# A change to a kernel

A Trainium2 kernel in raw Bass for eight cores. Each change is traced through the code before it is run; then its result is given, and at the end why.

## The inputs

From the reference program:

~~~python
D_MODEL = 1024
BATCH = 1
SEQ = 1024
DEPTH = 1
HY_WIDTH = 768
HY_ORDER = 2
HY_SHORT_CONV = 3
HY_EMB_DIM = 33
HY_FILTER_HIDDEN = 64
HY_FAST_DECAY = 0.3
HY_SLOW_DECAY = 1.5
HY_DECAY_TARGET = 1e-2
HY_MOD_SHIFT = 0.0
HEAD_DIM = 64
HEADS_PER_GROUP = 8
DILATED_GROUPS = ((128, 1), (512, 4), (2048, 16))
N_GROUPS = 3
AT_HEADS = N_GROUPS * HEADS_PER_GROUP
AT_QKV = AT_HEADS * HEAD_DIM
AT_WIDTH = HEADS_PER_GROUP * HEAD_DIM
BAND_BLOCK = 64
NORM_EPS = 1e-6
NEG_INF = -1e30
IN_COLS = 3 * HY_WIDTH + HY_WIDTH + 3 * AT_QKV + AT_WIDTH + 2 * D_MODEL
kernel_name = 'hybrid_hyena_dilated_attn_encoder_block'
_drawn_inputs = setup_inputs
def setup_inputs(seed: int = 0) -> dict:
    key = jax.random.key(seed)
    ks = jax.random.split(key, 20)
    f32 = jnp.float32
    def nrm(k, shape, scale):
        return jax.random.normal(k, shape, f32) * scale
    return {
        'x': nrm(ks[0], (BATCH, SEQ, D_MODEL), 1.0),
        'norm_g': 1.0 + nrm(ks[1], (DEPTH, D_MODEL), 0.05),
        'w_in': nrm(ks[2], (DEPTH, D_MODEL, IN_COLS), D_MODEL ** -0.5),
        'b_in': nrm(ks[3], (DEPTH, IN_COLS), 0.02),
        'conv_w': nrm(ks[4], (DEPTH, HY_SHORT_CONV, 3 * HY_WIDTH), HY_SHORT_CONV ** -0.5),
        'conv_b': nrm(ks[5], (DEPTH, 3 * HY_WIDTH), 0.02),
        'hf_w1': nrm(ks[6], (DEPTH, HY_EMB_DIM, HY_FILTER_HIDDEN), HY_EMB_DIM ** -0.5),
        'hf_b1': nrm(ks[7], (DEPTH, HY_FILTER_HIDDEN), 0.02),
        'hf_w2': nrm(ks[8], (DEPTH, HY_FILTER_HIDDEN, HY_FILTER_HIDDEN), HY_FILTER_HIDDEN ** -0.5),
        'hf_b2': nrm(ks[9], (DEPTH, HY_FILTER_HIDDEN), 0.02),
        'hf_w3': nrm(ks[10], (DEPTH, HY_FILTER_HIDDEN, HY_FILTER_HIDDEN), HY_FILTER_HIDDEN ** -0.5),
        'hf_b3': nrm(ks[11], (DEPTH, HY_FILTER_HIDDEN), 0.02),
        'hf_w4': nrm(ks[12], (DEPTH, HY_FILTER_HIDDEN, HY_ORDER * 2 * HY_WIDTH), 0.02),
        'hf_freq': 1.0 + nrm(ks[13], (DEPTH, HY_FILTER_HIDDEN), 0.05),
        'hy_skip': nrm(ks[14], (DEPTH, HY_ORDER, HY_WIDTH), 0.1),
        'q_norm_g': 1.0 + nrm(ks[15], (DEPTH, HEAD_DIM), 0.05),
        'k_norm_g': 1.0 + nrm(ks[16], (DEPTH, HEAD_DIM), 0.05),
        'w_hy_out': nrm(ks[17], (DEPTH, HY_WIDTH, D_MODEL), HY_WIDTH ** -0.5),
        'w_at_out': nrm(ks[18], (DEPTH, AT_WIDTH, D_MODEL), AT_WIDTH ** -0.5),
        'w_out': nrm(ks[19], (DEPTH, D_MODEL, D_MODEL), D_MODEL ** -0.5),
    }
def setup_inputs(seed=0):
    import zlib
    import numpy as np
    out = dict(_drawn_inputs(seed))
    spreads = {}
    factors = {'hf_b1': 4.566,
     'hf_b2': 4.061,
     'hf_b3': 3.887,
     'q_norm_g': 8.0,
     'k_norm_g': 8.0,
     'hf_freq': 2.681}
    for name, (base, spread) in spreads.items():
        noise = np.random.default_rng([zlib.crc32(name.encode()), seed]).standard_normal(out[name].shape)
        drawn = base * np.exp(spread * noise) if base else spread * noise
        out[name] = jnp.asarray(drawn.astype(out[name].dtype))
    for name, factor in factors.items():
        out[name] = (out[name] * factor).astype(out[name].dtype)
    return out
~~~

## The kernel

This version passes the check below. Parts that the changes do not touch are left out, as marked.

~~~python
from contextlib import ExitStack
import concourse.bass as bass
from concourse import mybir
F32 = mybir.dt.float32
F32R = mybir.dt.float32r
ACT = mybir.ActivationFunctionType
ALU = mybir.AluOpType
CORES = 8
P = 128
D = 1024
S = 1024
KT = D // P
HY = 768
HYT = HY // P
# ... lines 15 to 20 left out
COL_GATE_HY = 3 * HY
COL_QKV = 4 * HY
# ... lines 23 to 38 left out
CH = 128
CHUNKS = HY // CH
# ... lines 41 to 53 left out
class Panels:
# ... lines 55 to 66 left out
    def add_split(self, high, low):
        at = len(self.split)
        self.split.append(tuple(a.take(f"{self.name}_split{at}_{part}", [P, self.ELEMS], F32R)[:] for part, a in (("high", high), ("low", low))))
    def add_raw(self, arena):
        self.raw.append(arena.take(f"{self.name}_raw{len(self.raw)}", [P, self.ELEMS]))
    def load(self, eng, u, free=None):
        b = PANEL_RAWS[u]
        before = [n for n in range(u) if PANEL_RAWS[n] == b]
# ... lines 75 to 80 left out
    def high(self, act, u, free=None):
# ... lines 82 to 91 left out
class OutPanels:
    SLOT = (2, 0, 1, 2, 0, 1, 2, 3, 4)
    AT, HY, OUT = range(0, 2), range(2, 5), range(5, 9)
# ... lines 95 to 101 left out
    def load(self, eng, u):
# ... lines 103 to 105 left out
    def high(self, act, u):
# ... lines 107 to 120 left out
def normalise(nc, ps, keep, arena, over, io):
    xa, xb = keep["xa"], keep["xb"]
    sq, cols_in, cols_p, eps, panels = keep["sq"], keep["cols_in"], keep["cols_p"], keep["eps"], keep["panels"]
# ... lines 124 to 129 left out
    with ExitStack() as ctx:
# ... lines 131 to 135 left out
        bank = lambda t: ps[:, 2 * (t % 3):2 * (t % 3) + 2, :].rearrange("p a (k n) -> p (a k) n", n=P)
        with nc.Block() as block:
            @block.sync
            def _(sync):
# ... lines 140 to 143 left out
                for u in range(panels.n_raw):
                    panels.load(sync, u)
# ... lines 146 to 162 left out
            def _(act):
# ... lines 164 to 172 left out
                def high(t):
# ... lines 174 to 179 left out
                for t in range(KT):
# ... lines 181 to 183 left out
                    if t + 1 == KT:
                        panels.high(act, 0)
                    if t >= 1:
                        high(t - 1)
                high(KT - 1)
            @block.vector
            def _(dve):
# ... lines 191 to 193 left out
                def scale(t):
                    dve.wait_ge(rstd_done, t + 1)
                    dve.scalar_tensor_tensor(xt[:, t, :], xt[:, t, :], stat[:, 2, t:t + 1], gain[:], ALU.mult, ALU.mult).then_inc(scaled, 1)
# ... lines 197 to 217 left out
                dve.tensor_scalar(keep["q_gain"][:], keep["q_gain"][:], cols_p[:, ROW_QG:ROW_QG + 1], None, ALU.mult).then_inc(gains_ready, 1)
# ... lines 219 to 239 left out
def hyena_in(nc, ps, keep, arena, later, io, v_tok, x1_tok):
    xa, xb, xe, panels = keep["xa"], keep["xb"], keep["xe"], keep["panels"]
    ident, cols_in, cols_p, h_t, x2g = keep["sq"][:, 0, :], keep["cols_in"], keep["cols_p"], keep["h_t"], keep["x2g"]
# ... lines 243 to 255 left out
    with ExitStack() as ctx:
# ... lines 257 to 264 left out
        with nc.Block() as block:
            @block.sync
            def _(sync):
# ... lines 268 to 275 left out
                for u in range(panels.n_raw, SIDES // 2 + panels.n_raw):
                    panels.load(sync, u)
# ... lines 278 to 359 left out
            def _(act):
# ... lines 361 to 393 left out
                for n in range(SIDES):
                    if n % 2 == 0:
                        u = n // 2 + 1
                        panels.high(act, u, (proj_done, 2 * (u - 1)) if u >= 2 else None)
# ... lines 398 to 409 left out
            def _(dve):
                def taps(n, out, sources, count):
                    tap = [cols_p[:, n + 18 * j:n + 18 * j + 1] for j in range(3)]
                    shift = cols_p[:, ROW_CONV_B + n:ROW_CONV_B + n + 1]
                    dve.tensor_scalar(out, sources[0], tap[0], shift, ALU.mult, ALU.add).then_inc(conv_step, 1)
                    dve.wait_ge(conv_step, count + 1)
                    dve.scalar_tensor_tensor(out, sources[1], tap[1], out, ALU.mult, ALU.add).then_inc(conv_step, 1)
                    dve.wait_ge(conv_step, count + 2)
                    dve.scalar_tensor_tensor(out, sources[2], tap[2], out, ALU.mult, ALU.add).then_inc(conv_done, 1)
                def convolve(n):
# ... lines 420 to 424 left out
                    else:
# ... lines 426 to 429 left out
                        dve.tensor_tensor(before, before, mask[:], ALU.mult).then_inc(conv_step, 1)
                        dve.wait_ge(conv_step, 2 * FULL + 3 * i + 1)
                        taps(n, x2g[:, i, :], [z[:, n % 2, 1 + at:1 + at + P] for at in (LEFT, OWN, RIGHT)], 2 * FULL + 3 * i + 1)
                def mlp_layer(n):
# ... lines 434 to 441 left out
                    next_step(dve.tensor_scalar(arg_x[:], src, cols_p[:, ROW_HF + n:ROW_HF + n + 1], cols_p[:, ROW_HF + 3:ROW_HF + 4],
                                                ALU.add, ALU.mult))
                    next_step(dve.tensor_scalar(turns[:], arg_x[:], INV_2PI, ROUND, ALU.mult, ALU.add))
                    next_step(dve.tensor_scalar(turns[:], turns[:], -ROUND, None, ALU.add))
                    for part in TWO_PI:
                        next_step(dve.scalar_tensor_tensor(arg_x[:], turns[:], -part, arg_x[:], ALU.mult, ALU.add))
                    next_step(dve.tensor_scalar(arg_x[:], arg_x[:], PI_BELOW, -PI_BELOW, ALU.min, ALU.max))
                def scale_tile(i):
# ... lines 450 to 453 left out
                    for h in range(2):
                        x = xt[:, i % 2, 512 * h:512 * h + 512]
                        dve.scalar_tensor_tensor(x, x, stat[:, 2, i:i + 1], gain[h][:], ALU.mult, ALU.mult).then_inc(xe_by_dve, 1)
# ... lines 457 to 496 left out
def in_panels(w):
    out = [columns(w, first, 256) for first in range(0, 3 * HY, 256)]
# ... lines 499 to 502 left out
def own_inputs(nc, ps, keep, arena, later, io, mix):
    xa, xe, panels, ident, cols_p, eps = keep["xa"], keep["xe"], keep["panels"], keep["sq"][:, 0, :], keep["cols_p"], keep["eps"]
    k_t, q_t, val, x2g = keep["k_t"], keep["q_t"], keep["val"], keep["x2g"]
# ... lines 506 to 526 left out
        before = [n for n in range(at) if PANEL_SLOTS[U0 + n] == PANEL_SLOTS[U0 + at]]
# ... lines 528 to 564 left out
    with ExitStack() as ctx:
# ... lines 566 to 577 left out
        with nc.Block() as block:
            @block.sync
            def _(sync):
                for u in range(U0 + panels.n_raw, UNTIL):
                    panels.load(sync, u, (row_full, first_row[LAST_NATURAL + 1]))
# ... lines 583 to 633 left out
            def _(act):
                def split(u):
                    panels.high(act, u, free(u))
# ... lines 637 to 663 left out
            def _(dve):
# ... lines 665 to 687 left out
                def scale(i):
# ... lines 689 to 693 left out
                    dve.tensor_tensor(by_head, by_head, norm[0:w, r % RING, 2, :].unsqueeze(2).to_broadcast([w, HEADS, HD]), ALU.mult).then_inc(normed, 1)
                def turn(r):
                    kind, g = ROW_JOBS[rows[turned_rows[r]][0]]
                    if kind == "q":
                        dve.wait_ge(turned, r + 1)
                        dve.tensor_tensor(q_t[:, :, g, :], ps[:, TURN_BANK + r % 2, :].rearrange("p (a n) -> p a n", a=PAIRS),
                                          keep["q_gain"][:].unsqueeze(2).to_broadcast([P, PAIRS, P]), ALU.mult).then_inc(turn_kept, 1)
                    elif kind == "hy":
                        dve.wait_ge(turned, r + 1)
                        x = x2g[:, 2 * g:2 * g + 2, :]
                        dve.tensor_tensor(x, x, ps[:, TURN_BANK + r % 2, 0:2 * P].rearrange("p (a n) -> p a n", a=2), ALU.mult).then_inc(turn_kept, 1)
# ... lines 705 to 711 left out
class MixInputs:
    def __init__(self, ctx, nc, low, early, io, v_tok, x1_tok):
# ... lines 714 to 726 left out
        self.w4 = low.take("w4_all", [P, 2, HY])
# ... lines 728 to 731 left out
        self.inv_own2 = low.take("inv_own2", [P, 4, P])
# ... lines 733 to 737 left out
        self.own_rows = low.take("own_rows", [P, 4, P])
        self.zero = low.take("zero_taps", [P, 2, 2 * CH])
        assert at_w4 == early[0]
        self.w4z = Arena(nc, early[1], early[1] + 4 * Panels.ELEMS).take("w4_zero", [HD + 1, 2 * HY])
# ... lines 742 to 754 left out
        self.m_parts = [late.take(f"merged_{n}", [P, KT, P], F32R) for n in ("high", "low")]
# ... lines 756 to 764 left out
        last = len(panels.sources)
# ... lines 766 to 773 left out
    def load_first(self, eng, zero_ready):
# ... lines 775 to 780 left out
        eng.dma_start(self.inv_own2[:], self.io["inv_own2"]).then_inc(self.dft_in, 16)
# ... lines 782 to 806 left out
    step("filter", 0, 3)
    step("score", 4)
    step("exp", 4)
    step("taps", 1, 0)
    step("turn", 3)
    step("taps", 1, 1)
    step("weigh", 2)
    step("first", 0, 0, 0)
    step("score", 5)
    step("first", 0, 0, 1)
    step("exp", 5)
    step("turn", 4)
    step("spectrum", 0, 0)
    step("spectrum", 0, 1)
    step("weigh", 3)
    step("spectrum", 0, 2)
    step("spectrum", 0, 3)
    step("score", 6)
    step("exp", 6)
    step("spectrum", 0, 4)
    step("spectrum", 0, 5)
    step("turn", 5)
    step("spectrum", 0, 6)
    step("spectrum", 0, 7)
    step("weigh", 4)
    step("filter", 1, 0)
    step("score", 7)
    step("exp", 7)
    step("taps", 1, 2)
    step("turn", 6)
    step("filter", 1, 1)
    step("weigh", 5)
    step("taps", 1, 3)
    step("turn", 7)
    step("filter", 1, 2)
    step("weigh", 6)
    step("filter", 1, 3)
    step("weigh", 7)
    step("gate")
def lead_steps(step):
    step("second", 0, 0, 0)
    step("second", 0, 0, 1)
    step("out")
    step("first", 1, 0, 0)
    step("first", 1, 0, 1)
    step("taps", 2, 0)
    step("inverse", 0, 0)
    step("second", 0, 0, 2)
    step("second", 0, 0, 3)
    step("taps", 2, 1)
    for g in range(4):
        step("spectrum", 1, g)
    step("inverse", 0, 1)
    for g in range(4, 8):
        step("spectrum", 1, g)
def mix_period(step, k):
    c, b, f, e = k, k + 1, k + 2, k + 3
# ... lines 864 to 907 stand in the diff
    of(b, "second", 0, 3)
    of(f, "first", 0, 1)
    if f + 1 == CHUNKS:
# ... lines 911 to 923 stand in the diff
    for g in range(2):
        of(f, "spectrum", g)
    of(c, "second", 1, 2)
    for g in range(2, 4):
        of(f, "spectrum", g)
    of(c, "second", 1, 3)
    if f + 1 == CHUNKS:
        step("high", 0)
# ... lines 932 to 939 stand in the diff
    of(e, "taps", 1)
# ... lines 941 to 946 stand in the diff
        of(f, "spectrum", g)
def end_steps(step):
    step("up", 4, 1)
    for h in range(2):
        step("merge", h)
        step("turn_merged", h)
    for u in OutPanels.OUT:
        step("up", u)
    step("store")
def all_steps(step):
    attention_steps(step)
    lead_steps(step)
    for k in range(CHUNKS + 1):
        mix_period(step, k)
    end_steps(step)
def step_counts():
    order, nth, seen = {}, {}, {}
    def count(*step):
        seen[step[0]] = seen.get(step[0], 0) + 1
        order[step], nth[step] = len(order), seen[step[0]]
    all_steps(count)
    def latest(step, name, *args):
        same = lambda s: s[0] == name and all(a is None or a == b for a, b in zip(args, s[1:]))
        return max([nth[s] for s in order if same(s) and order[s] < order[step]], default=0)
    return nth, latest
WHOLE = [t for t in range(NV) if VALUE_TILES[t][3] == P]
SHORT = [t for t in range(NV) if VALUE_TILES[t][3] < P]
def attend_and_mix(ctx_all, nc, ps, keep, high, mix, io, out_rows, stored, late_gate):
    k_t, q_t, val, at_gate, ident, stat = keep["k_t"], keep["q_t"], keep["val"], keep["at_gate"], keep["sq"][:, 0, :], keep["stat"]
    o_high, o_low = keep["o_parts"]
    sc, og, p_t, p_short, dist = mix.scores, mix.out_gated, mix.p_t, mix.p_short, mix.dist
    h_t, x2g = keep["h_t"], keep["x2g"]
    y_high, y_low = keep["y_parts"]
    dft, inv_own1, inv_own2, spectra, ybuf, filt = mix.dft, mix.inv_own1, mix.inv_own2, mix.spectra, mix.ybuf, mix.filt
    v, x1, dec, w4, w4z, tapped, stage_f, folded = mix.v, mix.x1, mix.dec, mix.w4, mix.w4z, mix.tapped, mix.stage_f, mix.folded
    dft_in, w4_in, zero_in, dec_in, v_in, x1_in = mix.dft_in, mix.w4_in, mix.zero_in, mix.dec_in, mix.v_in, mix.x1_in
    own_rows, zero = mix.own_rows, mix.zero
    at_stage = high.at
    stages = [high.take(f"stage_data_{n}", [P, NJ, 2, CH]) for n in "ab"]
    mids = (mix.mid_a, high.take("data_mid_b", [P, NM, CH]))
    at_mid_t = high.at
    mid_t = high.take("data_mid_t", [P, NM, CH])
    back = high.take("data_back", [P, NJ, 2, CH])
    u = high.take("u_chunk", [P, NJ, CH])
    prods = high.take("products", [P, 2, 4, 2 * CH])
    y_own = high.take("y_own", [P, P])
    panels = OutPanels(ctx_all, nc, io, (mix.at_raw, at_stage), mix.at_split + [at_mid_t, mix.at_late])
    gates, x_own, merged, branch = keep["mix"], mix.x_own, mix.merged, mix.branch
    m_high, m_low = mix.m_parts
    half = lambda t: slice(64 * t, 64 * t + 64)
    m1 = lambda j, h, t: dft[half(t), j, half(h)]
    m2 = lambda kind, c: dft[:, 8 + kind, half(c)]
    i1 = lambda kind, c, side: dft[half(side), 11 + 2 * kind + c, :]
    i2 = lambda j, h, t: dft[half(t), 15 + j, half(h)]
    QUADS = [(t, h, t if h == 0 else 1 - t) for h in range(2) for t in range(2)]
    flat = lambda ap: ap.rearrange("p a c -> p (a c)") if len(ap.shape) == 3 else ap.rearrange("p a b c -> p (a b c)")
    slots = lambda n: slice(2 * (n % 2), 2 * (n % 2) + 2)
    first_bank = lambda c, o, n: ((0, 2 if c else 0), (4, 6))[o][n]
    filter_bank = lambda c: 2 if c >= 2 else 0
    spectrum_bank = lambda c, g: (2 if c else 0) + g % 2
    kept = lambda c: slice(0, 2) if c % 2 == 0 else slice(0, 3, 2)
    nth, latest = step_counts()
    y_count = lambda i: 2 * i + (i + 3) // 4
    with ExitStack() as ctx:
        zero_full, zero_ready, taps_full, row_cleared, taps_ready, folded_ready, f_full, f_kept, k_full, k_kept = sems(
            ctx, nc, "zero_full", "zero_ready", "taps_full", "row_cleared", "taps_ready", "folded_ready", "f_full", "f_kept", "k_full",
            "k_kept")
        sc_full, sc_ready, neg_ready, exp_done, pt_full, pt_kept, pv_done, rden_ready, o_ready, ot_full, ot_high, ot_low = sems(
            ctx, nc, "sc_full", "sc_ready", "neg_ready", "exp_done", "pt_full", "pt_kept", "pv_done", "rden_ready", "o_ready",
            "ot_full", "ot_high", "ot_low")
        [late_ready] = sems(ctx, nc, "late_gate_ready")
        last_gate, gate_full, gate_bias = late_gate
        sent_f = sems(ctx, nc, *[f"sent_f{j}" for j in range(NJ)])
        sent_d = [[sems(ctx, nc, f"sent_{'ab'[o]}{n}_even", f"sent_{'ab'[o]}{n}_odd") for n in range(2)] for o in range(2)]
        back_in = [sems(ctx, nc, f"back_in{n}_even", f"back_in{n}_odd") for n in range(2)]
        d_full, d_kept, x_full, prod_done, y_done, i_full, i_kept, r_full, r_used = sems(
            ctx, nc, "d_full", "d_kept", "x_full", "prod_done", "y_done", "i_full", "i_kept", "r_full", "r_used")
        x_own_in, at_gated, hy_full, branch_ready, merged_ready, m_turned, m_high_done, m_low_done, sum_full, o_added = sems(
            ctx, nc, "x_own_in", "at_gated", "hy_full", "branch_ready", "merged_ready", "m_turned", "m_high_done", "m_low_done", "sum_full", "o_added")
        own_full, own_kept, own_done, y_ready, y_high_done, y_low_done = sems(
            ctx, nc, "own_full", "own_kept", "own_done", "y_ready", "y_high_done", "y_low_done")
        def regroup_class(eng, c, o, n, classes):
            eng.wait_ge(d_kept, nth["first", c, o, n])
            if n == 0 and c:
                eng.wait_ge(x_full, nth["second", c - 1, o, 3])
            for j in range(4 * n, 4 * n + 4):
                if j in classes:
                    eng.dma_start(mids[o][class_rows(j)].rearrange("q m c -> q (m c)"), flat(stages[o][:, j:j + 1])).then_inc(sent_d[o][n][j % 2], 16)
        def regroup_time(eng, c, classes):
            eng.wait_ge(i_kept, 2 * c + 2)
            if c:
                eng.wait_ge(r_full, 2 * c)
            for j in range(NJ):
                if j in classes:
                    eng.dma_start(flat(back[:, j:j + 1]), mid_t[class_rows(j)].rearrange("q m c -> q (m c)")).then_inc(back_in[j // 4][j % 2], 16)
        def regroup_filter(eng, c, n, j):
            eng.wait_ge(f_kept, 4 * c + n + 1)
            if n == 0 and c:
                eng.wait_ge(k_full, 8 * c)
            eng.dma_start(filt[class_rows(j)].rearrange("q m o c -> q (m o c)"), flat(stage_f[:, j])).then_inc(sent_f[j], 16)
        with nc.Block() as block:
            @block.sync
            def _(sync):
                def load_dec_end(c):
                    sync.wait_ge(taps_ready, 4 * c)
                    mix.load_dec(sync, c, 2)
                    mix.load_dec(sync, c, 3)
                def gate():
                    sync.wait_ge(zero_ready, 2 * ZERO_PARTS)
                    mix.load_x1(sync, 0)
                def taps(c, n):
                    if n == 1 and c + 1 < CHUNKS:
                        sync.wait_ge(taps_ready, 4 * c + 2)
                        mix.load_dec(sync, c + 1, 0)
                        mix.load_dec(sync, c + 1, 1)
                def second(c, o, g):
                    if o == 1 and g == 0 and c + 3 < CHUNKS:
                        load_dec_end(c + 3)
                    if o == 1 and g == 1:
                        if c + 1 < CHUNKS:
                            sync.wait_ge(r_used, 2 * c + 2)
                            mix.load_x1(sync, c + 1)
                        if c + 3 < CHUNKS:
# ... lines 1070 to 1084 left out
                def load(u):
                    if u == 0:
                        sync.wait_ge(folded_ready, 2 * 4 * CHUNKS)
                    elif u == 1:
                        for n in range(2):
                            for odd in range(2):
                                sync.wait_ge(sent_d[0][n][odd], 32 * CHUNKS)
                    panels.load(sync, u)
                    if u == 2:
                        sync.wait_ge(taps_ready, 4 * CHUNKS)
                        sync.wait_ge(r_used, 2 * CHUNKS - 2)
# ... lines 1096 to 1102 left out
                do = dict(gate=gate, taps=taps, second=second, first=first, inverse=inverse, filter=filter, spectrum=spectrum, load=load, store=store)
# ... lines 1104 to 1125 left out
            def _(pe):
# ... lines 1127 to 1158 left out
                def zero_taps(o):
# ... lines 1160 to 1162 left out
                    pe.matmul(ps[0:1, 0, :], h_t[0:HD, 0:1], w4z[0:HD, HY * o:HY * o + 512], start=True, stop=True)
                    pe.matmul(ps[0:1, 1, 0:HY - 512], h_t[0:HD, 0:1], w4z[0:HD, HY * o + 512:HY * (o + 1)], start=True, stop=True).then_inc(zero_full, 1)
# ... lines 1165 to 1261 left out
                    if s:
                        pe.wait_ge(i_kept, 2 * c + s)
                    elif c:
                        pe.wait_ge(d_kept, nth["first", c - 1, 1, 1])
                    else:
                        pe.wait_ge(ot_high, 1)
                        pe.wait_ge(ot_low, 1)
                    for r in range(2):
                        for side in range(2):
                            y = ybuf[half(side), 2 * s:2 * s + 2, r, :]
                            out = ps[:, 6 + side, :]
                            if s or side:
                                last = pe.matmul(out, i1(1, r, side), y, start=(r == 0), stop=(r == 1), skip_group_check=True)
                            else:
                                pe.matmul(out[:, 0:CH], i1(0, r, side), y[:, 0, 0:CH], start=(r == 0), stop=(r == 1), skip_group_check=True)
                                pe.matmul(out[:, CH:2 * CH], i1(1, r, side), y[:, 0, CH:2 * CH], start=False, stop=(r == 1), skip_group_check=True)
                                pe.matmul(out[:, 2 * CH:4 * CH], i1(1, r, side), y[:, 1, :], start=False, stop=(r == 1), skip_group_check=True)
                    last.then_inc(i_full, 1)
                def last_product(c, n):
                    bank = (4, 6)[n]
                    step = ("last", c, n)
                    if n == 0:
                        pe.wait_ge(prod_done, latest(step, "second"))
                        pe.wait_ge(y_ready, latest(step, "own_last"))
                    else:
                        pe.wait_ge(i_kept, latest(step, "inverse"))
                        if c:
                            pe.wait_ge(own_kept, c)
                    for odd in range(2):
                        pe.wait_ge(back_in[n][odd], 32 * (c + 1))
                    for j0 in (4 * n, 4 * n + 2):
                        for h in range(2):
                            for j in (j0, j0 + 1):
                                for t in range(2):
                                    last = pe.matmul(ps[half(1 - t if j % 2 else t), bank + j % 2, (j % 4 // 2) * CH:(j % 4 // 2 + 1) * CH],
                                                     i2(j, h, t), back[half(t), j, h, :], start=(h == 0), stop=(h == 1), skip_group_check=True)
                    last.then_inc(r_full, 1)
                def own(c):
                    by_group = c + 1 == CHUNKS
                    if not by_group:
                        pe.wait_ge(y_done, y_count(nth["second", c, 1, 3]))
                    pe.wait_ge(i_kept, latest(("own", c), "inverse"))
                    pe.wait_ge(d_kept, nth["first", c, 1, 1])
                    for r, g in [(r, g) for g in range(4) for r in range(2)] if by_group else [(r, g) for r in range(2) for g in range(4)]:
                        if by_group and r == 0:
                            pe.wait_ge(y_done, y_count(nth["second", c, 1, g]))
                        for side in range(2):
                            out = ps[32 * g:32 * g + 32, 6 + side, 0:2 * CH]
                            y = ybuf[half(side), g, r, :]
                            if g or side:
                                last = pe.matmul(out, inv_own1[half(side), 2 + r, :], y, start=(r == 0), stop=(r == 1), skip_group_check=True)
                            else:
                                pe.matmul(out[:, 0:CH], inv_own1[half(0), r, :], y[:, 0:CH], start=(r == 0), stop=(r == 1), skip_group_check=True)
                                pe.matmul(out[:, CH:2 * CH], inv_own1[half(0), 2 + r, :], y[:, CH:2 * CH], start=False, stop=(r == 1),
                                          skip_group_check=True)
                    last.then_inc(own_full, 1)
                def own_last(c):
                    pe.wait_ge(own_kept, c + 1)
                    pe.wait_ge(prod_done, nth["second", c, 1, 3])
                    for b in range(4):
                        last = pe.matmul(ps[:, 5, 0:P], own_rows[:, b, :], inv_own2[:, b, :], start=(b == 0), stop=(b == 3))
                    last.then_inc(own_done, 1)
                def up(u, *half_of):
                    job = (panels.AT, panels.HY, panels.OUT)[int(u >= panels.HY[0]) + int(u >= panels.OUT[0])]
                    parts, bank = ((o_high, o_low), 0) if job is panels.AT else ((y_high, y_low), 2) if job is panels.HY else ((m_high, m_low), 0)
                    tiles = half_of if half_of else range(2)
                    first, end = job[0], job[-1]
                    pe.wait_ge(panels.low_done, u + 1)
                    if u == panels.AT[0]:
                        pe.wait_ge(d_kept, nth["first", CHUNKS - 1, 0, 1])
                        pe.wait_ge(k_kept, 8 * CHUNKS)
                        pe.wait_ge(ot_low, 1)
                    if job is panels.HY:
                        pe.wait_ge(y_low_done, 2 * (u - first) + tiles[-1] + 1)
                    if u == first and job is panels.OUT:
                        pe.wait_ge(at_gated, 1)
                    if job is panels.OUT:
                        pe.wait_ge(m_low_done, 1 + (u - first) // 2)
                    for k in tiles:
                        order = [(wp, xp, h) for wp, xp in SPLIT for h in range(2)]
                        if u == end and half_of != (0,) and u != panels.AT[-1]:
                            order.sort(key=lambda x: x[2])
                        for wp, xp, h in order:
                            last = pe.matmul(ps[:, bank + h, :], parts[xp][:, 2 * (u - first) + k, :], panels.part(u, wp)[:, k, h * 512:(h + 1) * 512],
                                             start=(u == first and k == 0 and wp == xp), stop=(u == end and k == 1 and wp == 1))
                            if half_of == (1,) and wp == 1:
                                last.then_inc(hy_full, 1)
                            elif u == panels.OUT[-1] and k == 1 and wp == 1:
                                last.then_inc(sum_full, 1)
                    if half_of != (0,) and u != panels.OUT[-1] and half_of != (1,):
                        last.then_inc(panels.used, 1)
                def turn_merged(h):
                    pe.wait_ge(merged_ready, h + 1)
                    pe.wait_ge(own_kept, CHUNKS)
                    for k in range(4 * h, 4 * h + 4):
                        last = pe.transpose(ps[:, 6 + h, (k % 4) * P:(k % 4 + 1) * P], merged[:, k * P:(k + 1) * P], ident)
                    last.then_inc(m_turned, 1)
                do = dict(up=up, turn_merged=turn_merged, score=score, turn=turn, weigh=weigh, out=out, zero=zero_taps, taps=taps, filter=filter, spectrum=spectrum, first=first,
                          second=second, inverse=inverse, last=last_product, own=own, own_last=own_last)
                all_steps(lambda name, *a: do[name](*a) if name in do else None)
            @block.scalar
            def _(act):
                act.wait_ge(late_ready, 1)
                act.activation(last_gate, last_gate, ACT.Sigmoid)
                def exp(e):
                    act.wait_ge(neg_ready, e + 1)
                    act.activation(sc[:, e % 2, :], sc[:, e % 2, :], ACT.Exp, bias=stat[:, 1, e:e + 1], scale=HEAD_SLOPE ** (e + 1),
                                   accum_out=stat[:, 2, e:e + 1]).then_inc(exp_done, 1)
                def turn(e):
                    act.wait_ge(pt_full, e + 1)
                    if e >= 2:
                        act.wait_ge(pv_done, e - 1)
                    act.activation(p_t[:, e % 2, 0:4, :].rearrange("p a n -> p (a n)"), ps[:, 4, :], ACT.Copy).then_inc(pt_kept, 1)
                    act.activation(p_short[0:64, e % 2].rearrange("p a n -> p (a n)"), ps[0:64, 6, 0:P * len(SHORT)], ACT.Copy).then_inc(pt_kept, 1)
                def out():
                    act.wait_ge(ot_full, 1)
                    act.activation(o_high[:].rearrange("p a n -> p (a n)"), ps[:, 7, :], ACT.Copy).then_inc(ot_high, 1)
                def filter(c, n):
                    at = 4 * c + n
                    act.wait_ge(f_full, at + 1)
                    if c:
                        for j in (2 * n, 2 * n + 1):
                            act.wait_ge(sent_f[j], 16 * c)
                    act.activation(stage_f[:, 2 * n:2 * n + 2].rearrange("p j h o c -> p h j (o c)"),
                                   ps[:, filter_bank(c):filter_bank(c) + 2, :].rearrange("p h (j n) -> p h j n", j=2), ACT.Copy).then_inc(f_kept, 1)
                def spectrum(c, g):
                    act.wait_ge(k_full, 8 * c + g + 1)
                    if c and g % 2 == 0:
                        act.wait_ge(prod_done, nth["second", c - 1, 0, g // 2])
                    if c >= 2:
                        act.wait_ge(prod_done, nth["second", c - 2, 1, g // 2])
                    if c == 1 and g == 0:
# ... lines 1394 to 1412 left out
                def own(c):
# ... lines 1414 to 1416 left out
                    act.activation(own_rows[:].rearrange("p (h a) n -> p h (a n)", h=2), ps[:, 6:8, 0:2 * CH], ACT.Copy).then_inc(own_kept, 1)
                def own_last(c):
                    act.wait_ge(y_ready, c + 1)
                    act.activation(y_high[:, c, :], y_own[:], ACT.Copy).then_inc(y_high_done, 1)
                def high(u):
                    if u == 0:
                        act.wait_ge(f_full, 4 * CHUNKS)
                        act.wait_ge(taps_ready, 4 * CHUNKS)
                    elif u == 1:
                        act.wait_ge(k_full, 8 * CHUNKS)
                        for j in range(NJ):
                            act.wait_ge(sent_f[j], 16 * CHUNKS)
                    elif u == 7:
                        act.wait_ge(r_full, 2 * CHUNKS)
                    elif u == 8:
                        act.wait_ge(prod_done, nth["second", CHUNKS - 1, 1, 3])
                    panels.high(act, u)
# ... lines 1434 to 1436 left out
                do = dict(high=high, turn_merged=turn_merged, exp=exp, turn=turn, out=out, filter=filter, spectrum=spectrum, first=first, inverse=inverse, own=own, own_last=own_last)
                all_steps(lambda name, *a: do[name](*a) if name in do else None)
            @block.vector
            def _(dve):
                dve.tensor_tensor(last_gate, gate_full, gate_bias[:], ALU.add).then_inc(late_ready, 1)
                def score(e):
# ... lines 1443 to 1450 left out
                    dve.tensor_scalar(stat[:, 1, e:e + 1], stat[:, 0, e:e + 1], -HEAD_SLOPE ** (e + 1), None, ALU.mult).then_inc(neg_ready, 1)
# ... lines 1452 to 1456 left out
                def gate():
# ... lines 1458 to 1461 left out
                    dve.tensor_tensor(og[:].rearrange("p (e d) -> p e d", d=HD), ps[:, 7, :].rearrange("p (e d) -> p e d", d=HD),
                                      stat[:, 3, :].unsqueeze(2).to_broadcast([P, HEADS, HD]), ALU.mult).then_inc(o_ready, 1)
                    dve.wait_ge(o_ready, 1)
                    dve.tensor_tensor(og[:], og[:], at_gate[:], ALU.mult).then_inc(o_ready, 1)
# ... lines 1466 to 1469 left out
                def zero_taps(o):
                    if o == 0:
                        dve.wait_ge(zero_in, 16 * 2)
                    dve.wait_ge(zero_full, o + 1)
                    for i in range(ZERO_PARTS):
                        cols = slice(2 * CH * i, 2 * CH * (i + 1))
                        dve.tensor_tensor(zero[32 * i:32 * i + 1, o], ps[0:1, 0:2, :].rearrange("p a n -> p (a n)")[:, cols],
                                          w4z[HD:HD + 1, HY * o + 2 * CH * i:HY * o + 2 * CH * (i + 1)], ALU.add).then_inc(zero_ready, 1)
                def taps(c, n):
                    at = 4 * c + n
                    dve.wait_ge(dec_in[n], 16 * (c + 1))
                    dve.wait_ge(taps_full, at + 1)
                    if at >= 2:
                        dve.wait_ge(folded_ready, 2 * at - 2)
                    t = tapped[:, n % 2]
                    op = dve.tensor_tensor(t.rearrange("p d j o c -> p (d j) o c"), ps[:, 0:2, :].rearrange("p d (j o c) -> p (d j) o c", j=2, o=2),
                                           dec[:, n].unsqueeze(2).to_broadcast([P, 4, 2, CH]), ALU.mult)
                    if n:
                        op.then_inc(taps_ready, 1)
                    else:
                        op.then_inc(row_cleared, 1)
                        dve.wait_ge(row_cleared, c + 1)
                        if c == 0:
                            dve.wait_ge(zero_ready, 2 * ZERO_PARTS)
                        at_row, at_col = 32 * (c // 2), CH * (c % 2)
                        dve.tensor_copy(t[0:1, 0, 0], zero[at_row:at_row + 1, :, at_col:at_col + CH]).then_inc(taps_ready, 1)
                def second(c, o, g):
                    at = nth["second", c, o, g]
                    spec = spectra[:, (1 + c % 2) if o else 0, g]
                    dve.wait_ge(x_full, at)
                    if g == 0:
                        dve.wait_ge(k_kept, 8 * c + 8)
                    if at > 2:
                        dve.wait_ge(y_done, y_count(at - 2))
                    prod = prods[:, at % 2]
                    dve.tensor_tensor(prod.rearrange("p (x k) n -> p x k n", x=2),
                                      ps[:, 4 + g % 2, :].rearrange("p (x n) -> p x n", x=2).unsqueeze(2).to_broadcast([P, 2, 2, 2 * CH]),
                                      spec.unsqueeze(1).to_broadcast([P, 2, 2, 2 * CH]), ALU.mult).then_inc(prod_done, 1)
                    dve.wait_ge(prod_done, at)
                    if o == 0:
                        dve.wait_ge(own_full, latest(("second", c, o, g), "own"))
                    else:
                        dve.wait_ge(i_full, latest(("second", c, o, g), "inverse", None, g // 2))
                    dve.tensor_tensor(ybuf[:, g, 0], prod[:, 0], prod[:, 3], ALU.subtract).then_inc(y_done, 1)
                    dve.tensor_tensor(ybuf[:, g, 1], prod[:, 1], prod[:, 2], ALU.add).then_inc(y_done, 1)
                    if g == 0:
                        dve.wait_ge(y_done, y_count(at) - 1)
                        dve.tensor_copy(ybuf[0:1, 0, :, 0:CH], prod[0:1, 0:4:3, 0:CH]).then_inc(y_done, 1)
                def last_product(c, n):
                    if n == 0:
                        dve.wait_ge(x1_in, 16 * (c + 1))
                        if c:
                            dve.wait_ge(d_full, nth["first", c - 1, 1, 1])
                    dve.wait_ge(r_full, 2 * c + n + 1)
                    pairs = lambda ap: ap[:, 4 * n:4 * n + 4, :].rearrange("p (a b) c -> p b a c", b=2)
                    bank = (4, 6)[n]
                    dve.tensor_tensor(pairs(u), ps[:, bank:bank + 2, 0:2 * CH].rearrange("p b (a c) -> p b a c", a=2), pairs(x1),
                                      ALU.mult).then_inc(r_used, 1)
                def own_last(c):
                    dve.wait_ge(own_done, c + 1)
                    if c:
                        dve.wait_ge(y_low_done, c)
                    dve.tensor_tensor(y_own[:], ps[:, 5, 0:P], x2g[:, c, :], ALU.mult).then_inc(y_ready, 1)
                    dve.wait_ge(y_high_done, c + 1)
                    dve.tensor_tensor(y_low[:, c, :], y_own[:], y_high[:, c, :].bitcast(F32), ALU.subtract).then_inc(y_low_done, 1)
                def low(u):
                    panels.low(dve, u)
                def gate_at():
                    dve.wait_ge(panels.used, len(panels.AT))
                    dve.wait_ge(x_full, nth["second", CHUNKS - 1, 0, 3])
                    dve.tensor_tensor(merged[:], ps[:, 0:2, :].rearrange("p a n -> p (a n)"), gates[:, D:2 * D], ALU.mult).then_inc(at_gated, 1)
                def merge(h):
                    cols = slice(512 * h, 512 * h + 512)
                    dve.wait_ge(hy_full, h + 1)
                    if h == 0:
                        dve.wait_ge(at_gated, 1)
                        dve.wait_ge(x_own_in, 16)
                    dve.tensor_tensor(branch[:, cols], ps[:, 2 + h, :], gates[:, cols], ALU.mult).then_inc(branch_ready, 1)
                    dve.wait_ge(branch_ready, h + 1)
                    dve.tensor_tensor(merged[:, cols], merged[:, cols], branch[:, cols], ALU.add).then_inc(merged_ready, 1)
                def turn_merged(h):
                    if h == 0:
                        return
                    for n in range(2):
                        tiles = slice(4 * n, 4 * n + 4)
                        dve.wait_ge(m_high_done, n + 1)
                        dve.tensor_tensor(m_low[:, tiles, :].rearrange("p k n -> p (k n)"), ps[:, 6 + n, :],
                                          m_high[:, tiles, :].rearrange("p k n -> p (k n)").bitcast(F32), ALU.subtract).then_inc(m_low_done, 1)
                def store():
                    for h in range(2):
                        cols = slice(512 * h, 512 * h + 512)
                        dve.wait_ge(sum_full, h + 1)
                        dve.tensor_tensor(x_own[:, cols], ps[:, h, :], x_own[:, cols], ALU.add).then_inc(o_added, 1)
                do = dict(low=low, gate_at=gate_at, merge=merge, turn_merged=turn_merged, store=store, score=score, turn=turn, gate=gate, out=out, zero=zero_taps, taps=taps, second=second, last=last_product, own_last=own_last)
                all_steps(lambda name, *a: do[name](*a) if name in do else None)
def program(nc, io, out):
    v_tok = nc.dram_tensor("v_tok_d", (CHUNKS, P, NJ * CH), F32).ap()
    x1_tok = nc.dram_tensor("x1_tok_d", (CHUNKS, P, NJ * CH), F32).ap()
    end = nc.sbuf_usable_end
    end_in = (end - 4 * Panels.ELEMS) // 64 * 64
    with ExitStack() as ctx:
        [stored] = sems(ctx, nc, "stored")
        ps = ctx.enter_context(nc.psum_tensor("psum", [P, 8, 512], F32))
        base = (nc.sbuf_base + 63) // 64 * 64
        kept = Arena(nc, base, end)
        keep = {"sq": kept.take("squares_sb", [P, 2, P]), "cols_in": kept.take("cols_in", [P, NB_IN]),
                "cols_p": kept.take("cols_p", [P, ROWS_P]), "eps": kept.take("eps_sb", [P, 1]),
                "q_gain": kept.take("q_gain", [P, PAIRS]), "stat": kept.take("softmax_stat", [P, 4, HEADS]),
                "x2g": kept.take("x2_gated", [P, HYT, P]), "h_t": kept.take("h_t", [P, S])}
        written_later = kept.at
        keep |= {"o_parts": [kept.take(f"o_{n}", [P, PAIRS, P], F32R) for n in ("high", "low")],
                "y_parts": [kept.take(f"y_{n}", [P, HYT, P], F32R) for n in ("high", "low")]}
        main = Arena(nc, kept.at, end)
        start = main.at
        keep["xa"] = [main.take(f"xa_{n}", [P, KT, NAT_A], F32R) for n in ("high", "low")]
        at_ext = main.at
        keep["xe"] = [main.take(f"xe_{n}", [P, KT, EXT], F32R) for n in ("high", "low")]
        keep["panels"] = Panels(ctx, nc, "win", main, in_panels(io["w_in"]), 2, Arena(nc, end_in, end))
        after = main.at
        keep["xb"] = [main.take(f"xb_{n}", [P, KT, NAT_B], F32R) for n in ("high", "low")]
        normalise(nc, ps, keep, Arena(nc, main.at, end_in), Arena(nc, at_ext, after), io)
        hyena_in(nc, ps, keep, Arena(nc, main.at, end_in), Arena(nc, written_later, start), io, v_tok, x1_tok)
# ... lines 1592 to 1706 left out
def kernel(**inputs):
# ... lines 1708 to 1719 left out
    w4 = given["hf_w4"][0].reshape(HD, 2, 2, HY)
    common["w4_zero"] = w4[:, :, 0].reshape(HD, 2 * HY)
    maps = []
    for core in range(CORES):
# ... lines 1724 to 1730 left out
        args["hf_w4"] = (w4[:, :, ::-1] if back else w4).reshape(HD, 4 * HY)
        args["left_mask"] = np.full((P, 1), 0.0 if r == 0 else 1.0, np.float32)
        args["inv_own1"], args["inv_own2"], args["alibi"] = own1[r], own2[r], distance_table(r)
# ... lines 1734 to 1740 left out
    for core in range(CORES):
# ... lines 1742 to 1745 left out
~~~

## The check

Each version is built for the chip and then run in the instruction-level simulator with its race detector on. The run must end, and the outputs must be finite and agree with the reference within bounds. A version can fail by a data race, a semaphore race, a deadlock, NaN or inf, wrong values, a read of memory that it has not written, or a refusal by the build. The simulator fills memory that was never written with NaN and refuses most reads of bytes that still belong to an earlier tile.

## Change 1, to the kernel above

~~~diff
--- before.py
+++ after.py
@@ -864,44 +864,46 @@
     def of(n, name, *args):
         if 0 <= n < CHUNKS:
             step(name, n, *args)
-    of(c - 1, "own_last")
+    if c + 1 < CHUNKS:
+        of(c - 1, "own_last")
     if c + 2 == CHUNKS:
         step("load", 2)
         step("up", 0)
-    if c + 1 == CHUNKS:
-        step("high", 4)
-        step("up", 2)
-        step("low", 4)
     of(f, "filter", 0)
     of(f, "taps", 2)
     of(c, "last", 0)
     of(c, "last", 1)
     if c + 1 == CHUNKS:
-        step("load", 6)
-        step("up", 3)
+        step("low", 2)
+        step("load", 4)
+        of(c - 1, "own_last")
     of(f, "filter", 1)
     of(f, "taps", 3)
     of(c, "first", 1, 0)
     of(c, "first", 1, 1)
     if c + 1 == CHUNKS:
+        step("up", 1)
+        step("high", 3)
+        step("low", 3)
+        step("load", 5)
+        step("up", 2)
+        step("high", 4)
+        step("low", 4)
+        step("load", 6)
+        step("up", 3)
         step("high", 5)
         step("gate_at")
         step("low", 5)
+        step("load", 7)
         step("up", 4, 0)
         step("high", 6)
         step("low", 6)
-        step("load", 7)
     if c + 2 == CHUNKS:
         step("high", 1)
-        step("low", 1)
-        step("load", 3)
     of(f, "filter", 2)
     of(b, "second", 0, 0)
     of(b, "second", 0, 1)
     of(f, "filter", 3)
-    if c + 2 == CHUNKS:
-        step("up", 1)
-        step("high", 2)
     of(f, "first", 0, 0)
     of(b, "inverse", 0)
     of(b, "second", 0, 2)
@@ -911,13 +913,8 @@
         step("load", 0)
     of(e, "taps", 0)
     of(c, "second", 1, 0)
-    if c + 2 == CHUNKS:
-        step("low", 2)
     of(b, "inverse", 1)
     of(c, "second", 1, 1)
-    if c + 2 == CHUNKS:
-        step("load", 4)
-        step("high", 3)
     if c + 1 == CHUNKS:
         step("high", 7)
         step("load", 8)
@@ -932,8 +929,7 @@
         step("low", 0)
         step("load", 1)
     if c + 2 == CHUNKS:
-        step("low", 3)
-        step("load", 5)
+        step("high", 2)
     if c + 1 == CHUNKS:
         step("low", 7)
         step("high", 8)
@@ -941,6 +937,9 @@
     for g in range(4, 6):
         of(f, "spectrum", g)
     of(c, "own")
+    if c + 2 == CHUNKS:
+        step("low", 1)
+        step("load", 3)
     if c + 1 == CHUNKS:
         step("low", 8)
     for g in range(6, 8):
~~~

### Trace

1. The diff, in order.
 - Hunk 1a: `own_last` at the head of a period now runs only for `c + 1 < CHUNKS` (PSUM bank 5, `y_own`, `y_high`, `y_low`).
 - Hunk 1b: at k=5, `high 4`, `up 2`, `low 4`, `load 6` and `up 3` leave their early places. After `last`, `low 2`, `load 4` and `own_last(c - 1)` enter.
 - Hunk 1c: after `first 1` a run of `up`, `high`, `low` and `load` steps for panels 1 to 7 enters (banks 0 to 3, panel slots, `panels.used`).
 - Hunk 1d: at k=4, `low 1`, `load 3`, `up 1` and `high 2` leave.
 - Hunk 2: at k=4, `low 2`, `load 4` and `high 3` leave.
 - Hunk 3: at k=4, `high 2` replaces `low 3` and `load 5`.
 - Hunk 4: at k=4, `low 1` and `load 3` follow `own`.

2. Periods. HY=768 and CH=128 give CHUNKS=6, so `for k in range(CHUNKS + 1)` runs k=0..6. Before, `of(c - 1, "own_last")` gave own_last(0..5) at k=1..6. After, the head call is made for k=0..4, giving own_last(0..3). The call inside `if c + 1 == CHUNKS` gives own_last(4) at k=5. At k=6, c+1=7, so neither condition holds. Does another place call own_last(5)? `end_steps` holds `up`, `merge`, `turn_merged` and `store`, and the rest of `mix_period` is printed in full. None calls it.

3. Consequence of the missing step. `y_low_done` is incremented only in DVE `own_last`, and now reaches 5. `up(4, 1)` has job HY, first=2, tiles=(1,), and waits for `2 * (u - first) + tiles[-1] + 1` = 6. PE can never pass it. `up(4, 0)` needs 5, which own_last(4) supplies. This hang lies in `end_steps`, after k=5.

4. Order at k=5, before that hang. PE now runs last(5,0), last(5,1), own_last(4); `low` and `load` are not PE steps. last(5,0) writes `bank + j % 2`, which is banks 4 and 5, columns 0 to 255. own_last(4) writes `ps[:, 5, 0:P]`, columns 0 to 127 of bank 5, with `start=(b == 0)`. The products of last(5,0) are read by DVE: `dve.wait_ge(r_full, 2 * c + n + 1)` is 11, then `ps[:, bank:bank + 2, 0:2 * CH]` is read and `r_used` incremented. Does PE wait for that read before overwriting bank 5?

5. The waits of own_last(4) are `own_kept >= 5` and `prod_done >= nth["second", 4, 1, 3]`. Both concern k=4 work: ACT's copy for own(4) and DVE's products there. The DVE queue places those products before last(5,0), so `prod_done` says nothing of the new read.

6. last(5,1) could still order it in passing. It waits for `i_kept` at the latest inverse (12), `own_kept >= 5` and `back_in[1][odd] >= 192`. The `back_in` DMAs follow `i_kept >= 12` and `r_full >= 10`. None follows `r_used` 11. Thus no chain leads from DVE's read of bank 5 to PE's overwrite.

7. In the old order own_last(4) came first, and last(5,0) waited with `pe.wait_ge(y_ready, latest(step, "own_last"))`, covering DVE's read of own_last's result. Now `latest` gives 4, meaning own_last(0..3), so that wait no longer involves own_last(4). The reverse dependency has no wait. The Trainium skill's PSUM page asks for semaphore guarding by bank and quadrant, and says a TensorE write against a VectorE read there raises a collision. Engines run independently, so matmul duration on PE is no substitute for an order.

8. The remaining moves. `low 1` then `load 3`, `low 2` then `load 4`, and `low 3` then `load 5` keep each load behind the low of the panel two earlier. Panel `load`/`high` bodies are partly left out, so their slot waits cannot be counted here. `up 1` at k=5 follows `high 1` and `low 1` of k=4, so `low_done >= 2` can be met. `gate_at` follows `up 1`, which supplies `panels.used`. The waits of `first` on banks 4 to 7 are left out. Nothing here removes the two findings.

9. Ranking. The dropped own_last(5) makes `up(4, 1)` wait for ever, on every schedule. Earlier in the run, at k=5, own_last(4) overwrites bank 5 with no order against DVE's read of last(5,0); that missing order also holds on every schedule, although actual overlap depends on timing. A detector that follows semaphores meets this pair before PE reaches the stuck wait. The forecast is a data race on PSUM bank 5, with the hang behind it as the main alternative.

Verdict before the run: it fails with a data race (chance of passing: 2 in 100).

### Result

The version failed with a data race.

~~~text
PsumBankConflict: PSUM bank conflict (core 0): PE WRITE(psum) and the earlier DVE READ(psum) both use PSUM bank 5, partitions 0-31, and nothing orders them: the earlier instruction is DVE instruction #471 and engine PE is only synchronized with DVE instructions through #469.
Prior Instruction I-7514 : DVE TensorTensor wait:S[r_full]>=11 out=[dt.float32@u_chunk_3483_set:[[1024, 128], [128, 2], [256, 2], [1, 128]]] in=[dt.float32@psum_set+2048:[[4096, 128], [512, 2], [1, 256]], dt.float32@x1_chunk_2090_set:[[1024, 128], [128, 2], [256, 2], [1, 128]]] op=AluOpType.mult  update:S[r_used]++1
Current Instruction I-6230 :  PE Matmult wait:S[prod_done]>=44 out=[dt.float32@psum_set+2560:[[4096, 128], [1, 128]]] in=[dt.float32@inv_own2_2094_set:[[512, 128], [1, 128]], dt.float32@own_rows_2097_set:[[512, 128], [1, 128]]] start_tensor_calc=True stop_tensor_calc=False tile_size=(128, 128) tile_position=(0, 0) 
~~~

## Trying a fix

Steps 4 to 7 found it: DVE #471 (`r_full` 11) reads bank 5 for last(5,0), while PE, synchronized through #469, starts own_last(4) after `prod_done` 44. Restoring `own_last` at every period's head supplies the `y_ready` order and own_last(5), missing by step 2; a wait alone would not.

~~~diff
--- before.py
+++ after.py
@@ -865,6 +865,5 @@
         if 0 <= n < CHUNKS:
             step(name, n, *args)
-    if c + 1 < CHUNKS:
-        of(c - 1, "own_last")
+    of(c - 1, "own_last")
     if c + 2 == CHUNKS:
         step("load", 2)
@@ -877,5 +876,4 @@
         step("low", 2)
         step("load", 4)
-        of(c - 1, "own_last")
     of(f, "filter", 1)
     of(f, "taps", 3)
~~~

At k=5 `own_last` precedes `last` again, so `latest` makes last(5,0) wait for `y_ready` 5; at k=6 own_last(5) brings `y_low_done` to 6 for `up(4, 1)`. The panel moves stay. Each split slot is refilled after the `up` that frees it, and each load follows the low two panels earlier. A left-out panel wait or memory overlap could still hide a second fault, but the printed order speaks for a pass. Chance of passing: 88 in 100.

The patched version passed the check.

The run confirms that the patched version passes the check, panel moves included; it was not run on a chip, and no run tested either hunk alone. The patch cures the fault. It gives up one part of the change, own_last(4) placed behind `last`. By the printed code, own_last(4) could perhaps stay behind `last` if PE's `own_last` waited for `r_used` 11, a `y_ready` wait came before bank 5 is next written, and own_last(5) were called again at k=6. That version was not run, and the waits of `first`, which writes banks 4 to 7 next, are left out.

## Why change 1 failed

Two engines may use one PSUM bank on the same partitions only where something, such as a semaphore wait, orders them; the rule comes from the message and from the skill's PSUM page. Before the change `prod_done`, waited for by own_last(4), also covered DVE's read of the earlier chunk's bank 5, which stands before those products in DVE's queue.

A run on a chip could go wrong: the page says such an overlap raises `PSUM_COLLISION` and colliding reads mostly return wrong data. How often the two would meet was not measured.

The trace in hindsight. The cause was reached: steps 4 to 6 hold and decide the case.

The result settles step 9's ranking: the bank conflict comes before the stuck wait. The hang of steps 2 and 3 is real by the code, but no run reached it. The patched version does not have it, since the call at the head of the period is unconditional again and k=6 makes own_last(5). Step 8 left the panel slot waits and PE's `first` to omitted lines; the failure did not test them, and the patched version keeps the panel moves and passes.

To carry over. When a PE step is moved past another that shares its PSUM bank, recheck which waits now cover the other step's reader, including waits computed with `latest`, whose count drops with the order. When a periodic call is made conditional, count its calls through the drain period.
